# A change to a kernel

A Trainium2 kernel in Tile for eight cores. Each change is traced through the code before it is run; then its result is given, and at the end why.

## The inputs

From the reference program:

~~~python
D_MODEL = 1024
BATCH = 1
SEQ = 2048
DEPTH = 1
GDN_HEADS = 8
GDN_HEAD_DIM = 128
GDN_WIDTH = GDN_HEADS * GDN_HEAD_DIM
GDN_CONV = 4
CHUNK = 64
CONV_WIDTH = 1024
SHORT_CONV = 3
MIX_WIDTH = GDN_WIDTH + CONV_WIDTH
EPS = 1e-6
PROJ_SPLITS = (
    3 * GDN_WIDTH,
    GDN_WIDTH,
    GDN_HEADS,
    GDN_HEADS,
    CONV_WIDTH,
    CONV_WIDTH,
    CONV_WIDTH,
    CONV_WIDTH,
)
PROJ_WIDTH = sum(PROJ_SPLITS)
kernel_name = "hybrid_gdn_shortconv_block"
_drawn_inputs = setup_float32
def setup_float32(seed: int = 0) -> dict:
    key = jax.random.key(0)
    ks = jax.random.split(key, 12)
    f32 = jnp.float32
    x = jax.random.normal(ks[0], (BATCH, SEQ, D_MODEL), f32)
    norm_in_w = 1.0 + 0.02 * jax.random.normal(ks[1], (DEPTH, D_MODEL), f32)
    w_in = jax.random.normal(ks[2], (DEPTH, D_MODEL, PROJ_WIDTH), f32) * D_MODEL ** -0.5
    conv_qkv_w = jax.random.normal(ks[3], (DEPTH, GDN_CONV, 3 * GDN_WIDTH), f32) * GDN_CONV ** -0.5
    A_log = jnp.log(jax.random.uniform(ks[4], (DEPTH, GDN_HEADS), f32, minval=1.0, maxval=16.0))
    dt = jnp.exp(jax.random.uniform(ks[5], (DEPTH, GDN_HEADS), f32,
                                    minval=math.log(1e-3), maxval=math.log(1e-1)))
    dt_bias = dt + jnp.log(-jnp.expm1(-dt))
    gdn_norm_w = 1.0 + 0.02 * jax.random.normal(ks[6], (DEPTH, GDN_HEAD_DIM), f32)
    conv_w = jax.random.normal(ks[7], (DEPTH, SHORT_CONV, CONV_WIDTH), f32) * SHORT_CONV ** -0.5
    conv_b = 0.01 * jax.random.normal(ks[8], (DEPTH, CONV_WIDTH), f32)
    w_out = jax.random.normal(ks[9], (DEPTH, MIX_WIDTH, D_MODEL), f32) * MIX_WIDTH ** -0.5
    final_norm_w = 1.0 + 0.02 * jax.random.normal(ks[10], (D_MODEL,), f32)
    return {"x": x, "norm_in_w": norm_in_w, "w_in": w_in, "conv_qkv_w": conv_qkv_w,
            "A_log": A_log, "dt_bias": dt_bias, "gdn_norm_w": gdn_norm_w,
            "conv_w": conv_w, "conv_b": conv_b, "w_out": w_out,
            "final_norm_w": final_norm_w}
def setup_float32(seed=0):
    import zlib
    import numpy as np
    out = dict(_drawn_inputs(seed))
    spreads = {}
    factors = {'norm_in_w': 2.811, 'gdn_norm_w': 7.763, 'conv_b': 8.0, 'final_norm_w': 2.923}
    for name, (base, spread) in spreads.items():
        noise = np.random.default_rng([zlib.crc32(name.encode()), seed]).standard_normal(out[name].shape)
        drawn = base * np.exp(spread * noise) if base else spread * noise
        out[name] = jnp.asarray(drawn.astype(out[name].dtype))
    for name, factor in factors.items():
        out[name] = (out[name] * factor).astype(out[name].dtype)
    return out
def setup_inputs():
    return {k: jnp.asarray(v).astype(jnp.bfloat16) for k, v in setup_float32(0).items()}
~~~

## The kernel

This version passes the check below.

~~~python
from concourse import mybir
import concourse.bass as bass
BF = mybir.dt.bfloat16
F32 = mybir.dt.float32
I32 = mybir.dt.int32
AF = mybir.ActivationFunctionType
OP = mybir.AluOpType
GROUPS = [list(range(8))]
EPS = 1e-6
def input_shard_spec():
    return {}
def bc(ap, axis, n):
    u = ap.unsqueeze(axis)
    shp = list(u.shape)
    shp[axis] = n
    return u.to_broadcast(shp)
def kernel(tc, ins, outs):
    nc = tc.nc
    out = outs[0]
    x = ins["x"][0]
    w_in = ins["w_in"][0].rearrange("(k p) c -> p k c", p=128)
    w_out = ins["w_out"][0].rearrange("(k p) c -> p k c", p=128)
    cq = ins["conv_qkv_w"][0]
    cw = ins["conv_w"][0]
    pid = nc.sync.partition_id()
    from contextlib import ExitStack
    with ExitStack() as es:
        cst = es.enter_context(tc.sbuf_pool(name="cst", bufs=1))
        big = es.enter_context(tc.sbuf_pool(name="big", bufs=4))
        wk = es.enter_context(tc.sbuf_pool(name="wk", bufs=2))
        ps = es.enter_context(tc.psum_pool(name="ps", bufs=2))
        def mm(o, l, r, start=True, stop=True, **kw):
            return nc.tensor.matmul(o, lhsT=l, rhs=r, start=start, stop=stop, **kw)
        warm = cst.tile([128, 1], F32, name="warm")
        nc.vector.memset(warm[:], 0.0)
        nc.scalar.activation(out=warm[:], in_=warm[:], func=AF.Exp)
        xt = [wk.tile([128, 1024], BF, tag="yt", name="xt0", bufs=1), wk.tile([128, 1024], BF, tag="oz", name="xt1", bufs=1)]
        def loadx(h):
            nc.sync.dma_start(out=xt[h][:], in_=x.rearrange("(s q) d -> s q d", s=4)[2 * h:2 * h + 2, bass.ds(pid * 64, 64), :])
        loadx(0)
        loadx(1)
        COLS = [0, 1024, 2048, 3072, 6160, 5136, 4112, 7184]
        W = [cst.tile([128, 8, 128], BF, name=f"w{i}") for i in range(8)]
        def loadw(i):
            return nc.sync.dma_start(out=W[i][:], in_=w_in[:, :, bass.ds(pid * 128 + COLS[i], 128)])
        loadw(1)
        loadw(0)
        prm = cst.tile([32, 128], BF, name="prm")
        nc.vector.memset(prm[:], 0.0)
        prn = cst.tile([32, 128], BF, name="prn")
        nc.vector.memset(prn[:], 0.0)
        nc.scalar.dma_start(out=prn[0:8, :], in_=ins["norm_in_w"][0].rearrange("(k p) -> k p", p=128))
        nc.scalar.dma_start(out=prn[8:9, :], in_=ins["gdn_norm_w"][:, :])
        wab = cst.tile([128, 8, 16], BF, name="wab")
        nc.scalar.dma_start(out=wab[:], in_=w_in[:, :, 4096:4112])
        dtb = cst.tile([128, 8], BF, name="dtb")
        nc.scalar.dma_start(out=dtb[:], in_=ins["dt_bias"][:, :].to_broadcast([128, 8]))
        alg = cst.tile([128, 8], BF, name="alg")
        nc.scalar.dma_start(out=alg[:], in_=ins["A_log"][:, :].to_broadcast([128, 8]))
        def order(inst, dep, sync=True):
            tc.add_manual_dep(inst.ins, dep.ins.name, mybir.DependencyInfo(mybir.DependencyClass.Sync if sync else mybir.DependencyClass.NoSync, mybir.DependencyReason.DATA), reason="order")
        ET = mybir.EngineType
        man = ExitStack()
        man.enter_context(tc.manual_schedule(engines={ET.PE, ET.DVE, ET.Activation}))
        ji = cst.tile([128, 128], I32, name="ji")
        ii = cst.tile([128, 128], I32, name="ii")
        nc.gpsimd.iota(ji[:], [[0, 128]], base=0, channel_multiplier=1)
        nc.gpsimd.iota(ii[:], [[1, 128]], base=0, channel_multiplier=0)
        xi = cst.tile([128, 128], I32, name="xi")
        nc.vector.tensor_tensor(out=xi[:], in0=ji[:], in1=ii[:], op=OP.bitwise_xor)
        pairi = cst.tile([128, 128], I32, name="pairi")
        identf = cst.tile([128, 128], F32, name="identf")
        nc.vector.tensor_tensor(out=identf[:], in0=ji[:], in1=ii[:], op=OP.is_equal)
        ident = cst.tile([128, 128], BF, name="ident")
        nc.vector.tensor_copy(out=ident[:], in_=identf[:])
        uincl = cst.tile([128, 128], F32, name="uincl")
        nc.vector.tensor_tensor(out=uincl[:], in0=ji[:], in1=ii[:], op=OP.is_le)
        lstr = cst.tile([128, 128], F32, name="lstr")
        nc.vector.tensor_tensor(out=lstr[:], in0=ji[:], in1=ii[:], op=OP.is_gt)
        negm = cst.tile([128, 128], BF, name="negm")
        nc.vector.tensor_scalar(out=negm[:], in0=lstr[:], scalar1=-1e30, scalar2=None, op0=OP.mult)
        ustr = cst.tile([128, 128], F32, name="ustr")
        nc.vector.tensor_tensor(out=ustr[:], in0=ji[:], in1=ii[:], op=OP.is_lt)
        xu = cst.tile([128, 128], F32, name="xu")
        nc.vector.tensor_tensor(out=xu[:], in0=xi[:], in1=ustr[:], op=OP.mult)
        onef = cst.tile([128, 128], F32, name="onef")
        nc.vector.memset(onef[:], 1.0)
        oneb = cst.tile([128, 1], BF, name="oneb")
        nc.vector.memset(oneb[:], 1.0)
        nh = cst.tile([128, 8], F32, name="nh")
        nc.vector.memset(nh[:], -0.5)
        pair = cst.tile([128, 128], F32, name="pair")
        nc.vector.tensor_single_scalar(out=pairi[:], in_=xi[:], scalar=63, op=OP.bitwise_and)
        pair_inst = nc.vector.tensor_scalar(out=pair[:], in0=pairi[:], scalar1=0.0, scalar2=None, op0=OP.is_equal)
        oh = cst.tile([128, 16], BF, name="oh")
        ohi = cst.tile([128, 16], I32, name="ohi")
        nc.vector.tensor_single_scalar(out=ohi[:], in_=xi[:, 0:16], scalar=15, op=OP.bitwise_and)
        nc.vector.tensor_scalar(out=oh[:], in0=ohi[:], scalar1=0.0, scalar2=None, op0=OP.is_equal)
        gv3 = cst.tile([128, 112], F32, name="gv3")
        nc.vector.memset(gv3[:], 0.0)
        pn = ps.tile([128, 32], BF, tag="g", name="pn")
        nc.tensor.transpose(pn[:], prn[:], ident[0:32, 0:32])
        nw = cst.tile([128, 16], F32, name="nw")
        gnw = nw[:, 8:9]
        ss = cst.tile([128, 2], F32, name="ss")
        rstd = cst.tile([128, 2], F32, name="rstd")
        mine = [cst.tile([128, 2, 8, 64], BF, name=f"mine{h}") for h in range(2)]
        ev = [big.tile([128, 8, 8, 64], BF, tag="big", name=f"ev{s}") for s in range(4)]
        junk = cst.tile([128, 1024], BF, name="junk")
        pg = ps.tile([128, 2, 16], F32, tag="o", bufs=1, name="pg")
        mine_inst = []
        def gather(s, dep=None):
            if dep is not None:
                m = mine[s // 2][0:1, s % 2, 0, 0:1]
                order(nc.gpsimd.tensor_copy(out=m, in_=m), dep)
            with tc.collective(replica_groups=GROUPS, shared_outs=[ev[s][:]], sems=1, stream=f"ag{s}") as cc:
                (recv,) = cc.sems
                inc = cc.remote_dma_broadcast_einops(ev[s][:].rearrange("p r k t -> p r (k t)"), mine[s // 2][:, s % 2].rearrange("p k t -> p (k t)"), remote_sem=recv, repeat="R p f -> S p R f")
                cc.wait_inc(recv, inc, acquire=[ev[s][:]])
        pt = [None, None]
        def square(h):
            nc.scalar.activation(out=junk[:], in_=xt[h][:], func=AF.Square, accum_out=ss[:, h:h + 1])
        def rms(h):
            nc.vector.tensor_scalar(out=ss[:, h:h + 1], in0=ss[:, h:h + 1], scalar1=1.0 / 1024, scalar2=EPS, op0=OP.mult, op1=OP.add)
            return nc.gpsimd.tensor_tensor(out=rstd[:, h:h + 1], in0=ss[:, h:h + 1], in1=nh[:, 0:1], op=OP.pow)
        xs = [wk.tile([128, 1024], BF, tag="yo", name="xs0", bufs=1), junk]
        def scale(h):
            nc.vector.tensor_scalar(out=xs[h][:], in0=xt[h][:], scalar1=rstd[:, h:h + 1], scalar2=None, op0=OP.mult)
            pt[h] = ps.tile([128, 8, 128], BF, tag="g", name=f"pt{h}")
            for kb in range(8):
                nc.tensor.transpose(pt[h][:, kb, :], xs[h][:, kb * 128:(kb + 1) * 128], ident[:])
        def norm(h, s):
            mine_inst.append(nc.vector.tensor_tensor(out=mine[h][:, s], in0=pt[h][:, :, s * 64:s * 64 + 64], in1=bc(nw[:, 0:8], 2, 64), op=OP.mult))
        square(0)
        square(1)
        negA = cst.tile([128, 8], F32, name="negA")
        nc.scalar.activation(out=negA[:], in_=alg[:], func=AF.Exp)
        nc.scalar.activation(out=warm[:], in_=warm[:], func=AF.Softplus)
        rms(0)
        scale(0)
        rsi = rms(1)
        nc.vector.tensor_copy(out=nw[:], in_=pn[:, 0:16])
        scale(1)
        norm(0, 0)
        gather(0)
        norm(0, 1)
        norm(1, 0)
        norm(1, 1)
        for h in range(2):
            for kb in range(8):
                for s in range(2):
                    mm(pg[s * 64:s * 64 + 64, h, :], mine[h][:, s, kb, :], wab[:, kb, :], start=(kb == 0), stop=(kb == 7))
        E = []
        for l in range(1, 7):
            t = cst.tile([128, 4, 128], BF, name=f"E{l}")
            order(nc.gpsimd.tensor_copy(out=t[:], in_=bc(ident[:], 1, 4)), rsi, False)
            E.append(t)
        pre = cst.tile([128, 2, 8], F32, name="pre")
        gsend = cst.tile([128, 8, 2, 2], F32, name="gsend")
        gall = cst.tile([128, 8, 2, 2], F32, name="gall")
        nc.vector.tensor_tensor(out=pre[:], in0=pg[:, :, 8:16], in1=bc(dtb[:], 1, 2), op=OP.add)
        nc.scalar.activation(out=pre[:], in_=pre[:], func=AF.Softplus)
        nc.vector.tensor_copy(out=gsend[:, :, :, 0].rearrange("p s h -> p h s"), in_=pg[:, :, 0:8])
        gi = nc.vector.scalar_tensor_tensor(out=gsend[:, :, :, 1].rearrange("p s h -> p h s"), in0=pre[:], scalar=-1.0, in1=bc(negA[:], 1, 2), op0=OP.mult, op1=OP.mult)
        with tc.collective(replica_groups=GROUPS, shared_outs=[gall[:]], sems=1, stream="gate") as cc:
            (recv,) = cc.sems
            inc = cc.remote_dma_broadcast_einops(gall[:].rearrange("p r h k -> p r (h k)"), gsend[:].rearrange("p r h k -> p r (h k)"), remote_sem=recv, rearrange="R P S F -> S P R F")
            cc.wait_inc(recv, inc, acquire=[gall[:]])
        gather(1, gi)
        order(loadw(2), gi)
        nc.sync.dma_start(out=prm[8:20, :], in_=cq[:, :].rearrange("j (b c) -> j b c", b=3)[:, :, bass.ds(pid * 128, 128)])
        nc.sync.dma_start(out=prm[20:23, :], in_=cw[:, bass.ds(pid * 128, 128)])
        nc.sync.dma_start(out=prm[23:24, :], in_=ins["conv_b"][:, bass.ds(pid * 128, 128)])
        loadw(3)
        for i in range(4, 8):
            loadw(i)
        def late_loads(dep):
            fnw2 = cst.tile([128, 512], BF, name="fnw2")
            xr = [cst.tile([128, 512], BF, name=f"xr{q}") for q in range(4)]
            wo = cst.tile([128, 16, 1024], BF, name="wo")
            for i in (2, 3, 0, 1):
                order(nc.sync.dma_start(out=wo[:, 4 * i:4 * i + 4, :], in_=w_out[:, 4 * i:4 * i + 4, :]), dep)
            for hf in range(2):
                pr, sl = slice(hf * 64, hf * 64 + 64), slice(hf * 512, hf * 512 + 512)
                order(nc.sync.dma_start(out=fnw2[pr, :], in_=ins["final_norm_w"][sl].unsqueeze(0).to_broadcast([64, 512])), dep)
                for q in range(4):
                    order(nc.sync.dma_start(out=xr[q][pr, :], in_=x[bass.ds(pid * 64 + q * 512, 64), sl]), dep)
            return fnw2, xr, wo
        gl = []
        for l in range(8):
            t = cst.tile([128, 128], BF, name=f"gge{l}")
            nc.vector.tensor_scalar(out=t[:], in0=xu[:], scalar1=float(2 ** l), scalar2=None, op0=OP.is_ge)
            gl.append(t)
        msk = []
        for l in range(7):
            t = cst.tile([128, 128], BF, name=f"msk{l}")
            nc.vector.tensor_tensor(out=t[:], in0=gl[l][:], in1=gl[l + 1][:], op=OP.subtract)
            msk.append(t)
        beta = cst.tile([128, 16], F32, name="beta")
        gv = gv3[:, 0:16]
        DT = cst.tile([128, 16, 128], BF, name="DT")
        EGB = cst.tile([128, 16, 128], BF, name="EGB")
        eg3 = cst.tile([128, 3, 16], F32, name="eg3")
        gc = cst.tile([128, 16], F32, name="gc")
        exps = []
        def genG():
            pgp = ps.tile([128, 2, 2, 4, 2], F32, tag="g", name="pgp")
            for h in range(2):
                for s in range(2):
                    for e in range(2):
                        q = slice(s * 64, s * 64 + 64)
                        mm(pgp[e * 64:e * 64 + 64, h, s], identf[:, q], gall[:, e::2, h, :])
            for o in (0, 64, 96):
                nc.vector.tensor_copy(out=gv3[:, o:o + 16].rearrange("p (h s m) -> p h s m", h=2, s=2), in_=pgp[:, :, :, :, 1])
            nc.scalar.activation(out=beta[:].rearrange("p (h s m) -> p h s m", h=2, s=2), in_=pgp[:, :, :, :, 0], func=AF.Tanh, scale=0.5)
            yield
            pgT = ps.tile([112, 128], F32, tag="g", name="pgT")
            mm(pgT[:], gv3[:], uincl[:])
            pgc = ps.tile([128, 3, 16], F32, tag="g", name="pgc")
            mm(pgc[:, 0, :], uincl[:], gv)
            mm(pgc[:, 1, :], lstr[:], gv)
            mm(pgc[:, 2, :], onef[:], gv)
            gT = cst.tile([112, 128], BF, name="gT")
            gr = cst.tile([112, 128], F32, name="gr")
            nc.vector.tensor_copy(out=gT[:], in_=pgT[:])
            nc.vector.tensor_tensor(out=gr[64:112], in0=pgT[64:112], in1=gT[64:112], op=OP.subtract)
            nc.vector.tensor_copy(out=gT[64:112], in_=gr[64:112])
            nc.vector.tensor_tensor(out=gT[96:112], in0=gr[96:112], in1=gT[96:112], op=OP.subtract)
            nc.vector.tensor_scalar(out=gc[:], in0=pgc[:, 0, :], scalar1=-1.0, scalar2=None, op0=OP.mult)
            exps.append(nc.scalar.activation(out=eg3[:], in_=pgc[:], func=AF.Exp))
            yield
            for sb in range(4):
                cs = slice(sb * 4, sb * 4 + 4)
                pe = ps.tile([128, 4, 128], F32, tag="g", name="pe")
                pm = ps.tile([128, 4, 128], F32, tag=["lev", "levtr", "S", "o"][sb], bufs=1, name="pm")
                for n in range(4):
                    c = sb * 4 + n
                    mm(pe[:, n, :], oh[0:112, c:c + 1].to_broadcast([112, 128]), gT[:])
                exps.append(nc.scalar.activation(out=EGB[:, cs, :], in_=pe[:], func=AF.Exp))
                for n in range(4):
                    c = sb * 4 + n
                    mm(pm[:, n, :], oh[0:112, c:c + 1].to_broadcast([112, 128]), gT[:], start=True, stop=False)
                    mm(pm[:, n, :], ident[:], negm[:], start=False, stop=True)
                    exps.append(nc.scalar.activation(out=DT[:, c, :], in_=pm[:, n, :], func=AF.Exp, bias=gc[:, c:c + 1]))
                if sb == 0:
                    nc.vector.tensor_scalar(out=beta[:], in0=beta[:], scalar1=0.5, scalar2=0.5, op0=OP.mult, op1=OP.add)
                yield
        def silu(out, in_):
            act = nc.scalar.activation(out=out, in_=in_, func=AF.Silu)
            for e in exps:
                order(act, e, False)
        Sf = cst.tile([128, 128], F32, name="Sf")
        mixo = [cst.tile([128, 8, 64], BF, name=f"mixo{q}") for q in range(4)]
        mixc = [cst.tile([128, 8, 64], BF, name=f"mixc{q}") for q in range(4)]
        allo = [cst.tile([128, 8, 64], BF, name=f"allo{q}") for q in range(4)]
        allc = [cst.tile([128, 8, 64], BF, name=f"allc{q}") for q in range(4)]
        def mixslice(m, sb):
            return m[sb][:].rearrange("p s t -> p (s t)")
        proj_last = [None]
        pp = ps.tile([128, 32], BF, tag="g", name="pp")
        nc.tensor.transpose(pp[:], prm[:], ident[0:32, 0:32])
        par_t = cst.tile([128, 32], F32, name="par_t")
        nc.vector.tensor_copy(out=par_t[:], in_=pp[:])
        def cqw(b, j):
            return par_t[:, 8 + j * 3 + b:9 + j * 3 + b]
        def cww(j):
            return par_t[:, 20 + j:21 + j]
        cbb = par_t[:, 23:24]
        def proj(blk, sb, res):
            p = ps.tile([128, 512], F32, tag="proj", name="pj")
            res.append(p)
            for kb in range(8):
                proj_last[0] = mm(p[:], W[blk][:, kb, :], ev[sb][:, :, kb, :], start=(kb == 0), stop=(kb == 7))
                if kb % 2 == 1:
                    yield
        prevP = [None, None, None]
        prevC = [None]
        Sb_prev = [None]
        st = [dict() for _ in range(4)]
        def genA(sb):
            d = st[sb]
            kq = d["kq"] = wk.tile([128, 4, 2, 128], BF, name="kq")
            kT = d["kT"] = wk.tile([128, 4, 128], BF, name="kT")
            vT = d["vT"] = wk.tile([128, 4, 128], BF, name="vT", bufs=1)
            dst = [kq[:, :, 1, :], kT[:], vT[:]]
            for b in (1, 0, 2):
                r = []
                yield from proj(b, sb, r)
                P = wk.tile([128, 515], BF, name=f"P{b}")
                if sb == 0:
                    nc.gpsimd.memset(P[:, 0:3], 0.0)
                else:
                    nc.gpsimd.tensor_copy(out=P[:, 0:3], in_=prevP[b][:, 512:515])
                prevP[b] = P
                if sb == 0 and b == 1:
                    nc.vector.tensor_copy(out=P[:, 3:515], in_=r[0][:])
                else:
                    nc.scalar.activation(out=P[:, 3:515], in_=r[0][:], func=AF.Copy)
                t = [wk.tile([128, 512], BF, name=f"t{j}") for j in range(4)]
                for j in range(4):
                    nc.vector.tensor_scalar(out=t[j][:], in0=P[:, j:j + 512], scalar1=cqw(b, j), scalar2=None, op0=OP.mult)
                    if j % 2 == 1:
                        yield
                nc.vector.tensor_tensor(out=t[0][:], in0=t[0][:], in1=t[1][:], op=OP.add)
                nc.vector.tensor_tensor(out=t[2][:], in0=t[2][:], in1=t[3][:], op=OP.add)
                yield
                nc.vector.tensor_tensor(out=t[0][:], in0=t[0][:], in1=t[2][:], op=OP.add)
                silu(dst[b], t[0][:].rearrange("p (n t) -> p n t", n=4))
                yield
        def genZ(sb):
            r = []
            yield from proj(3, sb, r)
            sz = st[sb]["sz"] = wk.tile([128, 512], BF, name="sz")
            silu(sz[:], r[0][:])
            yield
        def par(t, l, odd):
            b = 2 ** l
            return t.rearrange("p n (m e b) -> p n m e b", e=2, b=b)[:, :, :, odd, :]
        def genB(sb):
            d = st[sb]
            kq, kT, vT = d["kq"], d["kT"], d["vT"]
            cs = slice(sb * 4, sb * 4 + 4)
            qT = kq[:, :, 1, :]
            k2 = wk.tile([128, 4, 128], BF, tag="sq", name="k2")
            q2 = wk.tile([128, 4, 128], BF, tag="sq", name="q2")
            nc.scalar.activation(out=k2[:], in_=kT[:], func=AF.Square)
            nc.gpsimd.tensor_tensor(out=q2[:], in0=qT, in1=qT, op=OP.mult)
            qd = wk.tile([128, 4, 128], BF, name="qd")
            nc.gpsimd.tensor_tensor(out=qd[:], in0=qT, in1=EGB[:, cs, :], op=OP.mult)
            yield
            pss = ps.tile([128, 8], F32, tag="g", name="pss")
            for n in range(4):
                mm(pss[:, n:n + 1], k2[:, n, :], oneb[:])
                mm(pss[:, 4 + n:5 + n], q2[:, n, :], oneb[:])
            sq = wk.tile([128, 4], F32, name="sqq")
            nc.vector.tensor_scalar(out=sq[:], in0=pss[:, 4:8], scalar1=EPS, scalar2=128.0 * 128.0 * EPS, op0=OP.add, op1=OP.mult)
            sk = wk.tile([128, 4], F32, name="sk")
            nc.vector.tensor_scalar(out=sk[:], in0=pss[:, 0:4], scalar1=EPS, scalar2=None, op0=OP.add)
            rk = wk.tile([128, 4], F32, name="rk")
            nc.gpsimd.tensor_tensor(out=rk[:], in0=sk[:], in1=nh[:, 0:4], op=OP.pow)
            vk = wk.tile([128, 4, 2, 128], BF, name="vk")
            UAK = wk.tile([128, 4, 3, 128], BF, name="UAK")
            yield
            rc = wk.tile([128, 4], F32, name="rc")
            nc.vector.reciprocal(out=rc[:], in_=sk[:])
            cn = wk.tile([128, 4], F32, name="cn")
            cnb = wk.tile([128, 4], BF, name="cnb")
            ce = wk.tile([128, 4], F32, name="ce")
            cv = wk.tile([128, 4], F32, name="cv")
            nc.vector.scalar_tensor_tensor(out=cnb[:], in0=rc[:], scalar=-1.0, in1=beta[:, cs], op0=OP.mult, op1=OP.mult)
            pcb = ps.tile([128, 4, 128], F32, tag="g", name="pcb")
            for n in range(4):
                mm(pcb[:, n, :], cnb[:, n:n + 1].to_broadcast([128, 128]), ident[:])
            nc.vector.scalar_tensor_tensor(out=cn[:], in0=rc[:], scalar=-1.0, in1=beta[:, cs], op0=OP.mult, op1=OP.mult)
            nc.vector.tensor_tensor(out=ce[:], in0=cn[:], in1=eg3[:, 0, cs], op=OP.mult)
            yield
            nc.vector.tensor_tensor(out=kq[:, :, 0, :], in0=pcb[:], in1=kT[:], op=OP.mult)
            nc.vector.tensor_tensor(out=cv[:], in0=rk[:], in1=beta[:, cs], op=OP.mult)
            yield
            for n2 in range(2):
                pkk = ps.tile([128, 2, 2, 128], F32, tag="g", name="pkk")
                for m in range(2):
                    n = n2 * 2 + m
                    mm(pkk[:, m], kT[:, n, :], kq[:, n])
                nc.vector.tensor_tensor(out=UAK[:, n2 * 2:n2 * 2 + 2, 0:2, :], in0=pkk[:], in1=bc(DT[:, sb * 4 + n2 * 2:sb * 4 + n2 * 2 + 2, :], 2, 2), op=OP.mult)
                yield
            Um = [wk.tile([128, 4, 128], BF, name=f"Um{l}", bufs=1) for l in range(7)]
            R = wk.tile([128, 4, 128], BF, name="R")
            T = wk.tile([128, 4, 128], BF, name="T")
            nc.vector.tensor_tensor(out=Um[0][:], in0=UAK[:, :, 0, :], in1=bc(msk[0][:], 1, 4), op=OP.mult)
            nc.vector.tensor_tensor(out=R[:], in0=Um[0][:], in1=bc(ident[:], 1, 4), op=OP.add)
            for l in range(1, 7):
                nc.gpsimd.tensor_tensor(out=Um[l][:], in0=UAK[:, :, 0, :], in1=bc(msk[l][:], 1, 4), op=OP.mult)
            yield
            nc.vector.transpose(out=T[:].rearrange("p a b -> p (a b)"), in_=R[:].rearrange("p a b -> p (a b)"))
            ptk = ps.tile([128, 2, 4, 128], BF, tag="g", name="ptk")
            for n in range(4):
                nc.tensor.transpose(ptk[:, 0, n, :], kT[:, n, :], ident[:])
                nc.tensor.transpose(ptk[:, 1, n, :], vT[:, n, :], ident[:])
            yield
            for n in range(4):
                nc.scalar.activation(out=UAK[:, n, 2, :], in_=ptk[:, 0, n, :], func=AF.Copy, scale=eg3[:, 1, sb * 4 + n:sb * 4 + n + 1])
                nc.scalar.activation(out=vk[:, n, 1, :], in_=ptk[:, 0, n, :], func=AF.Copy, scale=ce[:, n:n + 1])
                nc.scalar.activation(out=vk[:, n, 0, :], in_=ptk[:, 1, n, :], func=AF.Copy, scale=cv[:, n:n + 1])
                if n % 2 == 1:
                    yield
            for l in range(1, 7):
                b = 2 ** l
                nb = 64 // b
                Et = E[l - 1]
                pe_ = ps.tile([128, 4, nb, b], F32, tag="lev", bufs=1, name="pe_")
                for n in range(4):
                    mm(pe_[:, n], Um[l][:, n, :], par(T[:], l, 0)[:, n])
                idb = bc(ident[:].rearrange("p (m e b) -> p m e b", e=2, b=b)[:, :, 0, :], 1, 4)
                nc.vector.tensor_tensor(out=par(Et[:], l, 0), in0=pe_[:], in1=idb, op=OP.add)
                yield
                ptr = ps.tile([128, 2, 4, nb, b], F32, tag="levtr", bufs=1, name="ptr")
                for n in range(4):
                    if l < 6:
                        mm(ptr[:, 1, n], R[:, n, :], par(Et[:], l, 0)[:, n])
                for n in range(4):
                    mm(ptr[:, 0, n], Et[:, n, :], par(R[:], l, 1)[:, n])
                if l < 6:
                    nc.scalar.activation(out=par(T[:], l, 0).rearrange("p n m b -> p (n m) b"), in_=ptr[:, 1].rearrange("p n m b -> p (n m) b"), func=AF.Copy)
                nc.scalar.activation(out=par(R[:], l, 1).rearrange("p n m b -> p (n m) b"), in_=ptr[:, 0].rearrange("p n m b -> p (n m) b"), func=AF.Copy)
                yield
            uw = wk.tile([128, 4, 2, 128], BF, name="uw")
            for n2 in range(2):
                puw = ps.tile([128, 2, 2, 128], F32, tag="g", name="puw")
                for m in range(2):
                    n = n2 * 2 + m
                    mm(puw[:, m], R[:, n, :], vk[:, n])
                nc.scalar.activation(out=uw[:, n2 * 2:n2 * 2 + 2], in_=puw[:], func=AF.Copy)
                yield
            QP = wk.tile([128, 4, 128], BF, name="QP")
            MT = wk.tile([128, 4, 128], BF, name="MT")
            for n2 in range(2):
                pqm = ps.tile([128, 2, 2, 128], F32, tag="g", name="pqm")
                s2 = slice(n2 * 2, n2 * 2 + 2)
                for m in range(2):
                    n = n2 * 2 + m
                    mm(pqm[:, m], uw[:, n, 1, :], UAK[:, n, 1:3, :])
                nc.vector.tensor_tensor(out=QP[:, s2, :], in0=pqm[:, :, 0, :], in1=qd[:, s2, :], op=OP.add)
                nc.scalar.activation(out=MT[:, s2, :], in_=pqm[:, :, 1, :], func=AF.Copy)
                yield
            d.update(sq=sq, UAK=UAK, uw=uw, QP=QP, MT=MT)
        def genC(sb):
            d = st[sb]
            UAK, uw, QP, MT = d["UAK"], d["uw"], d["QP"], d["MT"]
            po = ps.tile([128, 4, 128], F32, tag="o", bufs=1, name="po")
            for n in range(4):
                c = sb * 4 + n
                Sb = Sb_prev[0]
                if c < 15:
                    pS = ps.tile([128, 128], F32, tag="S", bufs=1, name="pS")
                    mm(pS[:], UAK[:, n, 2, :], uw[:, n, 0, :], start=True, stop=(c == 0))
                    Sn = wk.tile([128, 128], BF, name="Sn")
                    if c == 0:
                        nc.vector.tensor_copy(out=Sn[:], in_=pS[:])
                        nc.vector.tensor_copy(out=Sf[:], in_=pS[:])
                    else:
                        mm(pS[:], MT[:, n, :], Sb[:], start=False, stop=True)
                        nc.vector.scalar_tensor_tensor(out=Sn[:], in0=Sf[:], scalar=eg3[:, 2, c:c + 1], in1=pS[:], op0=OP.mult, op1=OP.add)
                        nc.vector.scalar_tensor_tensor(out=Sf[:], in0=Sf[:], scalar=eg3[:, 2, c:c + 1], in1=pS[:], op0=OP.mult, op1=OP.add)
                    Sb_prev[0] = Sn
                mm(po[:, n, :], uw[:, n, 0, :], UAK[:, n, 1, :], start=True, stop=(c == 0))
                if c > 0:
                    mm(po[:, n, :], Sb[:], QP[:, n, :], start=False, stop=True)
                yield
            sz = d["sz"]
            o2 = wk.tile([128, 4, 128], BF, tag="sq", name="o2")
            nc.scalar.activation(out=o2[:], in_=po[:], func=AF.Square)
            oz = wk.tile([128, 512], BF, name="oz", bufs=1)
            nc.vector.scalar_tensor_tensor(out=oz[:], in0=po[:].rearrange("p a b -> p (a b)"), scalar=gnw, in1=sz[:], op0=OP.mult, op1=OP.mult)
            yield
            pso = ps.tile([128, 8], F32, tag="g", name="pso")
            for n in range(4):
                mm(pso[:, n:n + 1], o2[:, n, :], oneb[:])
            mo = wk.tile([128, 4], F32, name="mo")
            nc.vector.tensor_tensor(out=mo[:], in0=pso[:, 0:4], in1=d["sq"][:], op=OP.add)
            yield
            ro = wk.tile([128, 4], F32, name="ro")
            nc.gpsimd.tensor_tensor(out=ro[:], in0=mo[:], in1=nh[:, 0:4], op=OP.pow)
            rob = wk.tile([128, 4], BF, name="rob")
            nc.vector.tensor_scalar(out=rob[:], in0=ro[:], scalar1=float(128.0 ** 0.5), scalar2=None, op0=OP.mult)
            yield
            pro = ps.tile([128, 512], F32, tag="g", name="pro")
            for n in range(4):
                mm(pro[:, n * 128:n * 128 + 128], rob[:, n:n + 1].to_broadcast([128, 128]), ident[:])
            nc.vector.tensor_tensor(out=mixslice(mixo, sb), in0=pro[:], in1=oz[:], op=OP.mult)
            yield
            a2a(allo[sb], mixo[sb], f"ao{sb}")
        def genD(sb):
            r = []
            yield from proj(4, sb, r)
            hc = wk.tile([128, 512], BF, name="hc", bufs=1)
            nc.scalar.activation(out=hc[:], in_=r[0][:], func=AF.Copy)
            yield from proj(5, sb, r)
            C = wk.tile([128, 514], BF, name="C")
            if sb == 0:
                nc.gpsimd.memset(C[:, 0:2], 0.0)
            else:
                nc.gpsimd.tensor_copy(out=C[:, 0:2], in_=prevC[0][:, 512:514])
            prevC[0] = C
            nc.vector.tensor_tensor(out=C[:, 2:514], in0=r[1][:], in1=hc[:], op=OP.mult)
            yield
            t = [wk.tile([128, 512], BF, name=f"ct{j}", tag=f"t{j}") for j in range(3)]
            nc.vector.tensor_scalar(out=t[0][:], in0=C[:, 0:512], scalar1=cww(0), scalar2=cbb, op0=OP.mult, op1=OP.add)
            nc.vector.tensor_scalar(out=t[1][:], in0=C[:, 1:513], scalar1=cww(1), scalar2=None, op0=OP.mult)
            yield
            nc.vector.tensor_scalar(out=t[2][:], in0=C[:, 2:514], scalar1=cww(2), scalar2=None, op0=OP.mult)
            nc.vector.tensor_tensor(out=t[0][:], in0=t[0][:], in1=t[1][:], op=OP.add)
            yield
            nc.vector.tensor_tensor(out=t[0][:], in0=t[0][:], in1=t[2][:], op=OP.add)
            yield from proj(6, sb, r)
            y = wk.tile([128, 512], BF, name="y", bufs=1)
            nc.vector.tensor_tensor(out=y[:], in0=r[2][:], in1=t[0][:], op=OP.mult)
            yield from proj(7, sb, r)
            szc = wk.tile([128, 512], BF, name="szc", bufs=1)
            silu(szc[:], r[3][:])
            nc.vector.tensor_tensor(out=mixslice(mixc, sb), in0=y[:], in1=szc[:], op=OP.mult)
            yield
            a2a(allc[sb], mixc[sb], f"ac{sb}")
        def a2a(dst, src, name):
            with tc.collective(replica_groups=GROUPS, shared_outs=[dst[:]], sems=1, stream=name) as cc:
                (recv,) = cc.sems
                inc = cc.remote_dma_broadcast_einops(dst[:], src[:], remote_sem=recv, rearrange="R P S F -> S P R F")
                cc.wait_inc(recv, inc, acquire=[dst[:]])
        def send_out(og, yo, name):
            with tc.collective(replica_groups=GROUPS, shared_outs=[og[:]], sems=1, stream=name) as cc:
                (recv,) = cc.sems
                inc = cc.remote_dma_broadcast_einops(og[:], yo, remote_sem=recv, repeat="R p f -> S p R f")
                cc.wait_inc(recv, inc, acquire=[og[:]])
        def rms_scale(total_ap):
            s2 = wk.tile([128, 1], F32, name="s2")
            nc.vector.tensor_scalar(out=s2[:], in0=total_ap, scalar1=1.0 / 1024, scalar2=EPS, op0=OP.mult, op1=OP.add)
            s3 = wk.tile([128, 1], F32, name="s3")
            nc.gpsimd.tensor_tensor(out=s3[:], in0=s2[:], in1=nh[:, 0:1], op=OP.pow)
            return s3
        def genO(q):
            p = ps.tile([128, 512], F32, tag="proj", name="pout")
            for src, base in ((allc[q], 8), (allo[q], 0)):
                for r in range(8):
                    for hf in range(2):
                        mm(p[hf * 64:hf * 64 + 64, :], src[:, r, :], wo[:, base + r, hf * 512:hf * 512 + 512], start=(base == 8 and r == 0), stop=(base == 0 and r == 7))
                    if r % 2 == 1:
                        yield
            yt = wk.tile([128, 512], F32, tag="yt", name="yt2", bufs=1)
            nc.vector.tensor_tensor(out=yt[:], in0=p[:], in1=xr[q][:], op=OP.add)
            s1 = wk.tile([128, 1], F32, name="s1")
            nc.scalar.activation(out=junk[:, 0:512], in_=yt[:], func=AF.Square, accum_out=s1[:])
            yield
            pt1 = ps.tile([128, 1], F32, tag="g", name="pt1")
            mm(pt1[:], pair[:], s1[:])
            s3 = rms_scale(pt1[:])
            yield
            yo = wk.tile([128, 512], BF, tag="yo", name="yo2", bufs=1)
            nc.vector.scalar_tensor_tensor(out=yo[:], in0=yt[:], scalar=s3[:], in1=fnw2[:], op0=OP.mult, op1=OP.mult)
            og = big.tile([128, 8, 512], BF, tag="big", name=f"ogq{q}")
            send_out(og, yo[:], f"ogq{q}")
            for hf in range(2):
                nc.sync.dma_start(out=out[0, q * 512:q * 512 + 512, hf * 512:hf * 512 + 512].rearrange("(r p) d -> p r d", p=64), in_=og[hf * 64:hf * 64 + 64, :, :])
            yield
        def run(*gens):
            live = [[g, 0, n] for g, n in gens]
            while live:
                live.sort(key=lambda e: (e[1] + 0.5) / e[2])
                e = live[0]
                try:
                    next(e[0])
                    e[1] += 1
                except StopIteration:
                    live.remove(e)
        def seq(*gs):
            for g in gs:
                yield from g
        nA, nZ, nB, nC, nD, nO, nG = 27, 5, 26, 8, 23, 11, 5
        g, a = genG(), genA(0)
        for who in "gagagagagg":
            next(g if who == "g" else a, None)
        for _ in a:
            pass
        man.close()
        gather(2, proj_last[0])
        fnw2, xr, wo = late_loads(proj_last[0])
        gather(3, proj_last[0])
        run((genB(0), nB), (seq(genA(1), genZ(0), genD(0)), nA + nZ + nD))
        run((genB(1), nB), (genC(0), nC), (seq(genA(2), genZ(1), genD(1)), nA + nZ + nD))
        run((genB(2), nB), (genC(1), nC), (seq(genA(3), genO(0), genZ(2), genD(2)), nA + nZ + nD + nO))
        run((genB(3), nB), (genC(2), nC), (seq(genO(1), genZ(3), genD(3)), nZ + nD + nO))
        run((genC(3), nC), (genO(2), nO))
        run((genO(3), nO))
~~~

## The check

Each version is built for the chip and then run in the instruction-level simulator with its race detector on. The run must end, and the outputs must be finite and agree with the reference within bounds. A version can fail by a data race, a semaphore race, a deadlock, NaN or inf, wrong values, a read of memory that it has not written, or a refusal by the build. The simulator fills memory that was never written with NaN and refuses most reads of bytes that still belong to an earlier tile. Tile gives a tile its slot at its first write; tiles of one tag take their slots in the order in which the code first writes them, while other ready work may be reordered; a deadlock over slots is found when the kernel is built.

## Change 1, to the kernel above

~~~diff
--- before.py
+++ after.py
@@ -51,6 +51,9 @@
         nc.vector.memset(prn[:], 0.0)
         nc.scalar.dma_start(out=prn[0:8, :], in_=ins["norm_in_w"][0].rearrange("(k p) -> k p", p=128))
         nc.scalar.dma_start(out=prn[8:9, :], in_=ins["gdn_norm_w"][:, :])
+        nc.sync.dma_start(out=prm[8:20, :], in_=cq[:, :].rearrange("j (b c) -> j b c", b=3)[:, :, bass.ds(pid * 128, 128)])
+        nc.sync.dma_start(out=prm[20:23, :], in_=cw[:, bass.ds(pid * 128, 128)])
+        nc.sync.dma_start(out=prm[23:24, :], in_=ins["conv_b"][:, bass.ds(pid * 128, 128)])
         wab = cst.tile([128, 8, 16], BF, name="wab")
         nc.scalar.dma_start(out=wab[:], in_=w_in[:, :, 4096:4112])
         dtb = cst.tile([128, 8], BF, name="dtb")
@@ -168,9 +171,6 @@
             cc.wait_inc(recv, inc, acquire=[gall[:]])
         gather(1, gi)
         order(loadw(2), gi)
-        nc.sync.dma_start(out=prm[8:20, :], in_=cq[:, :].rearrange("j (b c) -> j b c", b=3)[:, :, bass.ds(pid * 128, 128)])
-        nc.sync.dma_start(out=prm[20:23, :], in_=cw[:, bass.ds(pid * 128, 128)])
-        nc.sync.dma_start(out=prm[23:24, :], in_=ins["conv_b"][:, bass.ds(pid * 128, 128)])
         loadw(3)
         for i in range(4, 8):
             loadw(i)
@@ -203,6 +203,7 @@
         eg3 = cst.tile([128, 3, 16], F32, name="eg3")
         gc = cst.tile([128, 16], F32, name="gc")
         exps = []
+        par_t = cst.tile([128, 32], F32, name="par_t")
         def genG():
             pgp = ps.tile([128, 2, 2, 4, 2], F32, tag="g", name="pgp")
             for h in range(2):
@@ -220,6 +221,9 @@
             mm(pgc[:, 0, :], uincl[:], gv)
             mm(pgc[:, 1, :], lstr[:], gv)
             mm(pgc[:, 2, :], onef[:], gv)
+            pp = ps.tile([128, 32], BF, tag="g", name="pp")
+            nc.tensor.transpose(pp[:], prm[:], ident[0:32, 0:32])
+            nc.vector.tensor_copy(out=par_t[:], in_=pp[:])
             gT = cst.tile([112, 128], BF, name="gT")
             gr = cst.tile([112, 128], F32, name="gr")
             nc.vector.tensor_copy(out=gT[:], in_=pgT[:])
@@ -236,11 +240,13 @@
                 for n in range(4):
                     c = sb * 4 + n
                     mm(pe[:, n, :], oh[0:112, c:c + 1].to_broadcast([112, 128]), gT[:])
-                exps.append(nc.scalar.activation(out=EGB[:, cs, :], in_=pe[:], func=AF.Exp))
                 for n in range(4):
                     c = sb * 4 + n
                     mm(pm[:, n, :], oh[0:112, c:c + 1].to_broadcast([112, 128]), gT[:], start=True, stop=False)
                     mm(pm[:, n, :], ident[:], negm[:], start=False, stop=True)
+                exps.append(nc.scalar.activation(out=EGB[:, cs, :], in_=pe[:], func=AF.Exp))
+                for n in range(4):
+                    c = sb * 4 + n
                     exps.append(nc.scalar.activation(out=DT[:, c, :], in_=pm[:, n, :], func=AF.Exp, bias=gc[:, c:c + 1]))
                 if sb == 0:
                     nc.vector.tensor_scalar(out=beta[:], in0=beta[:], scalar1=0.5, scalar2=0.5, op0=OP.mult, op1=OP.add)
@@ -257,10 +263,6 @@
         def mixslice(m, sb):
             return m[sb][:].rearrange("p s t -> p (s t)")
         proj_last = [None]
-        pp = ps.tile([128, 32], BF, tag="g", name="pp")
-        nc.tensor.transpose(pp[:], prm[:], ident[0:32, 0:32])
-        par_t = cst.tile([128, 32], F32, name="par_t")
-        nc.vector.tensor_copy(out=par_t[:], in_=pp[:])
         def cqw(b, j):
             return par_t[:, 8 + j * 3 + b:9 + j * 3 + b]
         def cww(j):
@@ -556,7 +558,7 @@
                 yield from g
         nA, nZ, nB, nC, nD, nO, nG = 27, 5, 26, 8, 23, 11, 5
         g, a = genG(), genA(0)
-        for who in "gagagagagg":
+        for who in "gaggaggaaa":
             next(g if who == "g" else a, None)
         for _ in a:
             pass
~~~

### Trace

1. Hunks in order.
   - The three DMAs into `prm[8:24]` move up to just after the `prn` loads.
   - Their old place after `order(loadw(2), gi)` is emptied.
   - `par_t` (SBUF, [128,32] F32) is now named before `genG`.
   - `pp` (PSUM, tag "g", [128,32] BF), its transpose and the copy into `par_t` go into `genG`'s second stage, between the `pgc` matmuls and the `gT` copy.
   - The `EGB` Exp moves below the `pm` matmuls, and the `DT` Exps get their own loop.
   - The old `pp` block after `proj_last` goes.
   - The interleave string becomes "gaggaggaaa".

2. Moved `prm` DMAs: who writes those bytes first? `nc.vector.memset(prm[:], 0.0)` stands above them, and rows 8–23 are then overwritten. Tile tracks this write-after-write, and `pid` is already computed. Rows 0–7 and 24–31 keep the memset zeros, so the transpose reads only written memory.

3. Is `par_t` written before its reader? `cqw` is used in `genA` only after `proj` has yielded four times, in the fifth `a` step. In "gaggaggaaa" the fifth `a` is the last character, and the second `g`, which writes `par_t`, is the third. The counts are five `g` and five `a`; the five `g` steps cover stage 1, stage 2 and three of the four `sb` trips. `genG` has six yields: pgp, pgT and four for `sb`. Does trip `sb`=3 then go missing?

4. Recount of step 3. The old string "gagagagagg" holds g,a,g,a,g,a,g,a,g,g: six `g`, four `a`. The new one holds g,a,g,g,a,g,g,a,a,a: five `g` and five `a`. So five `next(g)` calls cover pgp, pgT/pgc, and `sb` 0, 1 and 2. The body for `sb`=3 is never traced: `for _ in a` drains only `a`, and `g` is not used again. `EGB[:, 12:16]` and `DT[:, 12:16]` would then have no writer, while `genB(3)` reads both (`EGB[:, cs, :]`, `DT[:, sb * 4 + ...]`). That is a genuine fault, a read of unwritten memory, provided a run gets that far.

5. Slots of tag "g", bufs=2, one bank each. The first-write order is `pn`, `pt0`, `pt1`, `pgp`, `pgT`, `pgc`, then `pp`. `pn` is freed by the `nw` copy, and `pt0` and `pt1` by the `norm` calls. `pgp` is freed by the three `gv3` copies and the Tanh, all written before `pgT`. So `pgT` takes one slot and `pgc` takes the other once `pgp` is released. `pp` is the third tile and needs `pgT` or `pgc` gone.

6. When do they go? `pgT` is read by `nc.vector.tensor_copy(out=gT[:], in_=pgT[:])` and by the `gr` subtract. `pgc` is read by the `gc` tensor_scalar on VectorE and the `eg3` Exp. The VectorE readers are all written after `nc.vector.tensor_copy(out=par_t[:], in_=pp[:])`.

7. Can VectorE run the `gT` copy before the `par_t` copy? This region is inside `tc.manual_schedule(engines={ET.PE, ET.DVE, ET.Activation})`, closed only at `man.close()`. On its name and arguments, code order is kept on those three engines. The Trainium skill states that VectorE's queue is strict FIFO, so a waiting `par_t` copy also holds everything behind it.

8. The cycle: the `pp` transpose on TensorE waits for the slot of `pgT` or `pgc`. Either release needs a VectorE read (`gT`/`gr`, or `gc`). Those reads stand behind the `par_t` copy. The `par_t` copy needs the `pp` transpose. The old code wrote `pp` only where earlier "g" tiles had their readers already placed. Here both slots are held by tiles whose readers come later, whatever the timing.

9. `EGB` move: `pe` keeps its "g" slot during the `pm` matmuls, which go to `lev`, `levtr`, `S` and `o`, other banks. The Exp still follows the matmuls it reads, and the next `pe` has the second slot. No wait runs backwards there, and `exps` gains the same entries. Operands stay legal: the bf16 transpose into `pp` has the same shapes as before.

10. Weighing: the slot cycle of step 8 is met while the kernel is built, before any instruction is simulated. The missing `sb`=3 trip of step 4 would be met only in a run. The first failure expected is a deadlock over tag "g", resting on the manual order of VectorE.

Verdict before the run: it deadlocks (chance of passing: 3 in 100).

### Result

The version deadlocked.

~~~text
concourse.bass_interp.DeadlockException: Deadlock detected!
Tile ogq0_1576 (needed by I-1578, InstRemoteDMABroadcastHostgenTriggerAnt from kernel.py::512) is waiting for a slot of tag 'big' of pool 'big' (bufs=4); all of that tag's slots are held by ev0_185, ev1_186, ev2_187, ev3_188.
Tile pp_377 (needed by I-378, InstMatmult from kernel.py::225) is waiting for a slot of tag 'g' of pool 'ps' (bufs=2); all of that tag's slots are held by pgT_371, pgc_373.
If the tiles on a line above must be live at the same time, raise bufs= for their tag or give some of them another tag.
Core 0, ins I-379, InstTensorCopy from kernel.py::226 deadlocked waiting for instruction I-378, InstMatmult from kernel.py::225 to complete in instruction I-379
Core 0, ins I-382, InstTensorCopy from kernel.py::229 deadlocked waiting for instruction I-379, InstTensorCopy from kernel.py::226 to start in instruction I-382
Core 0, ins I-383, InstTensorTensor from kernel.py::230 deadlocked waiting for instruction I-382, InstTensorCopy from kernel.py::229 to complete in instruction I-383
Core 0, ins I-384, InstTensorCopy from kernel.py::231 deadlocked waiting for instruction I-383, InstTensorTensor from kernel.py::230 to complete in instruction I-384
Core 0, ins I-384, InstTensorCopy from kernel.py::231 deadlocked waiting for instruction I-382, InstTensorCopy from kernel.py::229 to complete in instruction I-384
Core 0, ins I-385, InstTensorTensor from kernel.py::232 deadlocked waiting for instruction I-383, InstTensorTensor from kernel.py::230 to complete in instruction I-385
Core 0, ins I-385, InstTensorTensor from kernel.py::232 deadlocked waiting for instruction I-382, InstTensorCopy from kernel.py::229 to complete in instruction I-385
Core 0, ins I-385, InstTensorTensor from kernel.py::232 deadlocked waiting for instruction I-384, InstTensorCopy from kernel.py::231 to complete in instruction I-385
[cut]
~~~

## Trying a fix

Step 8 found this cycle: I-378, the `pp` transpose, wants a slot held by `pgT_371` and `pgc_373`; I-382, the `gT` copy, stands behind I-379, the `par_t` copy. `pp` can follow the readers of `pgT` and `pgc`. Step 4's missing sixth `g` needs mending too.

~~~diff
--- before.py
+++ after.py
@@ -222,7 +222,4 @@
             mm(pgc[:, 1, :], lstr[:], gv)
             mm(pgc[:, 2, :], onef[:], gv)
-            pp = ps.tile([128, 32], BF, tag="g", name="pp")
-            nc.tensor.transpose(pp[:], prm[:], ident[0:32, 0:32])
-            nc.vector.tensor_copy(out=par_t[:], in_=pp[:])
             gT = cst.tile([112, 128], BF, name="gT")
             gr = cst.tile([112, 128], F32, name="gr")
@@ -233,4 +230,7 @@
             nc.vector.tensor_scalar(out=gc[:], in0=pgc[:, 0, :], scalar1=-1.0, scalar2=None, op0=OP.mult)
             exps.append(nc.scalar.activation(out=eg3[:], in_=pgc[:], func=AF.Exp))
+            pp = ps.tile([128, 32], BF, tag="g", name="pp")
+            nc.tensor.transpose(pp[:], prm[:], ident[0:32, 0:32])
+            nc.vector.tensor_copy(out=par_t[:], in_=pp[:])
             yield
             for sb in range(4):
@@ -559,5 +559,5 @@
         nA, nZ, nB, nC, nD, nO, nG = 27, 5, 26, 8, 23, 11, 5
         g, a = genG(), genA(0)
-        for who in "gaggaggaaa":
+        for who in "gaggaggagaa":
             next(g if who == "g" else a, None)
         for _ in a:
~~~

Every reader of `pgT` and `pgc` now precedes `pp` in code order, so both slots can be released without `par_t`. The new string has six `g` and five `a`: all four `sb` trips are traced, and `par_t` is written in the second `g`, before the fifth `a` reads it. The remaining risk is a wait between the interleaved `proj` and `pe` matmuls; they use different tags, and each `pe` has its Exp before its slot is needed again. Chance of passing: 93 in 100.

The patched version passed the check.

The pass confirms that the build finds slots for every tile and that the outputs agree; the patched version was not run on a chip. The move of `pp` and the new interleave string ran together, so neither is proven alone. The patch cures the fault for the check. It gives up only the early place of `pp` before the `gT` copy: the transpose stays in `genG`'s second stage. Above `pgT` is another place the code allows, untested.

## Why change 1 failed

The deciding rule is the code's: `tc.manual_schedule` covers VectorE, and the "to start" wait in the message shows the code order being kept there. A VectorE read that stands behind the waiting tile's own reader can therefore never free its slot, and here the release of each of the two holders, `pgT` and `pgc`, needed such a read. The line about `ogq0` is likely a consequence: the `ev` tiles are freed by `proj` matmuls queued behind the stuck transpose. Before the change `pp` came ahead of the first `genG` step, when the readers of `pn`, `pt0` and `pt1` were already placed.

On a chip. The build stops while the instructions are being ordered, so no program exists and nothing reaches a chip.

The trace in hindsight. Step 8 decided it, with steps 5 to 7. Step 4's count stands as well: five `g` against six yields in `genG`, a fault that the failing build never reached. The patched version has six `g` and five `a` in "gaggaggagaa", so no run showed what the missing `sb`=3 trip alone would do. Step 7 inferred the manual order from the name and arguments of `manual_schedule`; the message's "to start" wait settles it.

To carry over. When a PSUM tile is moved between the writers and readers of other tiles of its tag under a manual order, list the slots still held there and check that at least one holder's release stands behind neither the new tile's first write nor its own reader. When an interleave string is edited, recount its letters against the generator's yields.
